# A change to a kernel

A Trainium2 kernel in Tile. Each change is traced through the code before it is run; then its result is given, and at the end why.

## The inputs

From the reference program:

~~~python
D_MODEL = 2048
BATCH = 1
SEQ = 128
DEPTH = 2
DEC_BATCH = 1
DEC_SEQ = 128
PAST_LEN = 128
GRID_W = 64
N_MIXERS = 2
N_HYENA = (DEPTH + 1) // 2
N_RET = DEPTH // 2
D_FF = 4 * D_MODEL
EPS = 1e-6
HYENA_ORDER = 2
FILTER_BANDS = 16
FILTER_EMB = 1 + 2 * FILTER_BANDS
FILTER_WIDTH = 64
DECAY_FAST_PCT = 0.3
DECAY_SLOW_PCT = 1.5
DECAY_TARGET = 1e-2
MIN_DECAY = math.log(DECAY_TARGET) / DECAY_SLOW_PCT
MAX_DECAY = math.log(DECAY_TARGET) / DECAY_FAST_PCT
RET_HEADS = 8
RET_DK = D_MODEL // RET_HEADS
RET_DV = 2 * D_MODEL // RET_HEADS
RET_CHUNK = 128
ROPE_BASE = 10000.0
kernel_name = "hyena_retnet_prefix_dit_step"
~~~

The reference program's inputs, by name, type and shape:

~~~text
x_prompt: float32 [1, 128, 2048]
x_sample: float32 [1, 128, 2048]
state_ret: float32 [1, 1, 2, 8, 256, 512]
c: float32 [1, 2048]
c_ctx: float32 [2048]
w_ada: float32 [2, 2048, 12288]
b_ada: float32 [2, 12288]
norm_g: float32 [2, 2, 2048]
final_g: float32 [2048]
hy_w_in: float32 [1, 2048, 6144]
hy_b_in: float32 [1, 6144]
hy_conv_w: float32 [1, 3, 6144]
hy_conv_b: float32 [1, 6144]
hy_f_w1: float32 [1, 33, 64]
hy_f_b1: float32 [1, 64]
hy_f_w2: float32 [1, 64, 64]
hy_f_b2: float32 [1, 64]
hy_f_w3: float32 [1, 64, 64]
hy_f_b3: float32 [1, 64]
hy_f_freq: float32 [1, 3, 64]
hy_f_wout: float32 [1, 64, 8192]
hy_f_skip: float32 [1, 2, 2048]
hy_w_out: float32 [1, 2048, 2048]
hy_b_out: float32 [1, 2048]
ret_w_qkvg: float32 [1, 2048, 12288]
ret_decay: float32 [1, 2, 8]
ret_gn_g: float32 [1, 4096]
ret_w_o: float32 [1, 4096, 2048]
mlp_w1: float32 [2, 2048, 8192]
mlp_w2: float32 [2, 8192, 2048]
~~~

## The kernel

This version passes the check below. Parts that the changes do not touch are left out, as marked.

~~~python
import math
from collections import deque
from contextlib import ExitStack
import numpy as np
import concourse.bass as bass
import concourse.tile as tile
from concourse import mybir
from concourse._compat import with_exitstack
F32 = mybir.dt.float32
F32R = mybir.dt.float32r
AF = mybir.ActivationFunctionType
ALU = mybir.AluOpType
PSUM = bass.MemoryType.PSUM
P = 128
D = 2048
KT = 16
EPS = 1e-6
LOOK = 3
# ... lines 19 to 30 stand in the diff
_HC = {"ident": 0, "ones": 128, "C": 256, "nS": 384, "C1": 512, "S": 640, "Ci": 768, "nSi": 896}
NHC = 1024
_RC = {"cos": 0, "sin": 128, "q0": 256, "q1": 384, "kcol": 512, "dpos": 514, "dneg": 642, "mlow": 770, "mup": 898}
NRC = 1026
NRK = 514
class _Late:
    pool = None
    def tile(self, *a, **k):
        return self.pool.tile(*a, **k)
@with_exitstack
def hybrid_trunk_kernel(ctx: ExitStack, tc, a):
    nc = tc.nc
    V, S, T, G = nc.vector, nc.scalar, nc.tensor, nc.gpsimd
    ctx.enter_context(tc.manual_schedule())
    per = ctx.enter_context(tc.tile_pool(name="per", bufs=1))
    rawp = ctx.enter_context(tc.tile_pool(name="raw", bufs=NRAW))
    splp = ctx.enter_context(tc.tile_pool(name="spl", bufs=LOOK + 1))
    hp = ctx.enter_context(tc.tile_pool(name="hp", bufs=8))
    nrm = ctx.enter_context(tc.tile_pool(name="nrm", bufs=1))
    adap = ctx.enter_context(tc.tile_pool(name="adap", bufs=1))
# ... lines 51 to 57 stand in the diff
        o = _COLS[name][0] + i
        return cols[:, o:o + n]
    def hcm(name):
        o = _HC[name]
        return hc[0][:, o:o + 128] if o < 256 else hc[1][:, o - 256:o - 128]
# ... lines 63 to 74 left out
    modT = [per.tile([P, 6, KT, 2], F32, name=f"mod{l}") for l in range(2)]
    Amod = [per.tile([P, 2, KT, 2], F32, name=f"amod{l}") for l in range(2)]
    gbo = per.tile([P, KT, 2], F32, name="gbo")
# ... lines 78 to 103 stand in the diff
    def used(k):
        uses[k] -= 1
        if uses[k] == 0:
            del raws[k]
            stream["live"] -= 1
            dma_more()
    def ada_finish(l, v, half, ps):
        ks = slice(8 * half, 8 * half + 8)
        tr = nrm.tile([P, 8, 32], F32, tag="adatr", name="adatr")
        V.transpose(out=tr.rearrange("p k m -> p (k m)"), in_=ps)
        V.tensor_tensor(
            out=modT[l][:, v, ks], in0=tr[:, :, 0:2],
            in1=col("b_ada", l * 96 + v * 16 + 8 * half, 8).unsqueeze(2).broadcast_to([P, 8, 2]), op=ALU.add)
# ... lines 117 to 133 left out
    def ada_state_of(u):
# ... lines 135 to 138 left out
        st_ = ada_state[k]
        st_["left"] -= 1
        return st_
    def ada_mm(st_, lhsT, rhs, last):
        if "ps" not in st_:
            st_["ps"] = pside.tile([P, 256], F32, tag="s", name="ada_ps")
# ... lines 145 to 165 left out
    def ada_pe(u):
        st_ = ada_state_of(u)
# ... lines 168 to 172 left out
    def ada_dve(u):
        st_ = ada_state_of(u)
        _, l, v, half, i, k, r = u
        w = raws[u[1:5]].rearrange("p (k c) -> p k c", k=2)
        kt = 2 * i + k
        if "acc" not in st_:
            while sums:
                sums.popleft()()
            st_["acc"] = adap.tile([P, 2, 1024], F32, tag="adaacc", name="adaacc")
        acc = st_["acc"][:, r]
# ... lines 183 to 185 left out
        else:
            V.tensor_scalar(out=acc, in0=w[:, k], scalar1=sc, scalar2=None, op0=ALU.mult)
            st_[r] = True
        used(u[1:5])
        ada_done(u, st_)
    def consume():
        if stream["unit"] >= len(plan):
            return False
        dma_more()
        if plan[stream["unit"]] is None:
            stream["unit"] += 1
            return True
        u = plan[stream["unit"]]
        stream["unit"] += 1
        if u[0] == "ap":
            ada_pe(u)
            return True
# ... lines 203 to 218 stand in the diff
        n = len(pending)
        while pending and (n or every):
            n -= 1
            more = pending.popleft()()
            if callable(more):
                pending.append(more)
    def at(delay, f):
        clock["seq"] += 1
        side.append((clock["step"] + delay, clock["seq"], f))
        side.sort(key=lambda e: e[:2])
    def run_one():
        side.pop(0)[2]()
    def tick():
        clock["step"] += 1
        while side and side[0][0] <= clock["step"]:
            run_one()
# ... lines 235 to 242 stand in the diff
        wh, wl = w
# ... lines 244 to 280 stand in the diff
        accs = [pacc.tile([P, 512], F32, tag="acc", name="accv") for _ in range(2)]
        for i in range(8):
            while not ready:
                consume()
            _, wh, wl = ready.popleft()
            wh, wl = (w.rearrange("p (k c) n -> p k (c n)", k=2) for w in (wh, wl))
            for k in range(2):
                x = act(2 * i + k)
                first, last = i == 0 and k == 0, i == 7 and k == 1
                for r in range(2):
                    hi, lo = (x[:, o + r * 128:o + (r + 1) * 128] for o in (0, 256))
                    T.matmul(accs[r], hi, wh[:, k, :], start=first, stop=False)
                    T.matmul(accs[r], hi, wl[:, k, :], start=False, stop=False)
                    T.matmul(accs[r], lo, wh[:, k, :], start=False, stop=last)
            top_up()
            flush()
            if i == 7:
                pending.append(lambda: ev(accs))
            tick()
    def fill():
# ... lines 301 to 307 stand in the diff
        t = nrm.tile([P, 1], F32, tag="warm", name="warm")
        S.activation(out=t, in_=eps, func=func)
    def residual(l, vec, j, acc, last):
        x = x_of(j)
        for r in range(2):
            V.scalar_tensor_tensor(out=x[:, r * 128:(r + 1) * 128], in0=acc[:, r * 128:(r + 1) * 128],
                                   scalar=modT[l][:, vec, j, r:r + 1], in1=x[:, r * 128:(r + 1) * 128],
                                   op0=ALU.mult, op1=ALU.add)
        if last:
            square(j)
    def square(j):
        if j == 0:
            sq_acc[0] = nrm.tile([P, 256], F32, tag="sqacc", name="sqacc")
            S.activation(out=sq_acc[0], in_=x_of(0), func=AF.Square)
            return
        sq = nrm.tile([P, 256], F32, tag="sq", name="sq")
        if j == 15:
            V.tensor_tensor(out=sq, in0=x_of(j), in1=x_of(j), op=ALU.mult)
        else:
            S.activation(out=sq, in_=x_of(j), func=AF.Square)
        if j < 15:
            V.tensor_tensor(out=sq_acc[0], in0=sq_acc[0], in1=sq, op=ALU.add)
        else:
            sq_acc.append(sq)
    def rstd_a():
        ps = pside.tile([P, 2], F32, tag="s", name="ms_ps")
        sqs = [sq_acc[0], sq_acc.pop()]
        for r in range(2):
            for i, sq in enumerate(sqs):
                T.matmul(ps[:, r:r + 1], sq[:, r * 128:(r + 1) * 128], hcm("ones")[:, 0:1],
                         start=(i == 0), stop=(i == 1))
        rt = nrm.tile([P, 2], F32, tag="rt", name="rt")
        S.activation(out=rt, in_=ps, func=AF.Sqrt, bias=eps)
        V.reciprocal(rt, rt)
        dg = nrm.tile([P, 2, 128], F32, tag="dg", name="dg")
        for r in range(2):
            V.tensor_scalar(out=dg[:, r], in0=hcm("ident"), scalar1=rt[:, r:r + 1], scalar2=float(D),
                            op0=ALU.mult, op1=ALU.mult)
        return dg
    def rstd_b(dg):
        rp = pside.tile([P, 256], F32, tag="s", name="rstd_ps")
        T.matmul(rp, hcm("ones"), dg.rearrange("p r t -> p (r t)"), start=True, stop=True)
        return rp
    def rstd_of():
        return rstd_b(rstd_a())
    def norm_mod(l, h, pool):
        fill()
# ... lines 355 to 371 stand in the diff
                for r in range(2):
                    sc, sh = Amod[l][:, h, kt, r:r + 1], modT[l][:, 3 * h, kt, r:r + 1]
                    o, x = h32[:, k, r * 128:(r + 1) * 128], t[:, k, r * 128:(r + 1) * 128]
                    if (k, r) != (1, 1):
                        S.activation(out=o, in_=x, func=AF.Identity, scale=sc, bias=sh)
# ... lines 377 to 396 stand in the diff
    hy_in = []
    for b in range(8):
        hy_in += [part * 16 + 2 * b + i for part in range(3) for i in range(2)]
    def ws(name, idx, n, n_half):
        return [("w",) + idx(t, h) for t, h in order(n, n_half)]
    def full(name, *lead):
        return lambda t, h: ((name,) + lead + (t,), h)
    def weave(main, extra, head=0, tail=0):
        span, m = main[head:len(main) - tail], len(extra)
        out, j = main[:head], 0
        n, i = sum(u[1][0] != "w_o" for u in span), 0
        for u in span:
            out.append(u)
            i += u[1][0] != "w_o"
            while j < m and (j + 1) * n <= (i + 1) * m:
                out.append(extra[j])
                j += 1
        return out + extra[j:] + main[len(main) - tail:]
    def ada(l, vs, n_pe, lead=0):
        out = []
        for half in range(2):
            for v in vs:
                for i in range(8):
                    if (i + 1) * n_pe // 8 > i * n_pe // 8 or (half == 0 and v == vs[0] and i < lead):
                        out.append(("ap", l, v, half, i))
                    else:
                        out += [("ad", l, v, half, i, k, r) for k in range(2) for r in range(2)]
                if n_pe < 8:
                    out += [None] * 4
        return out
    def mlp_plan(l):
        out = []
        for q in range(4):
            out += ws("w1", lambda t, h: (("w1", l, 16 * q + t), h), 16, 2)
            out += ws("w2", lambda t, h: (("w2", l, q, t), h), 16, 2)
# ... lines 432 to 435 left out
    for h in range(8):
        for lo, n in ((0, 4), (4, 4), (8, 4)):
            if lo == 4:
                ret_plan[h > 2] += [("w", ("w_qkvg", h, 4 + i // 2), i % 2) for i in range(8)]
            else:
                ret_plan[h > 2] += ws("w_qkvg", lambda t, hf: (("w_qkvg", h, lo + t), hf), n, 2)
# ... lines 442 to 461 stand in the diff
        V.tensor_scalar(out=e[1], in0=e[0], scalar1=2.0, scalar2=None, op0=ALU.add)
        V.reciprocal(e[1], e[1])
        V.tensor_tensor(out=e[1], in0=e[1], in1=e[0], op=ALU.mult)
        V.tensor_tensor(out=e[2], in0=e[1], in1=e[1], op=ALU.mult)
        V.memset(e[3], 1.0 / 19.0)
        for m in range(8, -1, -1):
            V.tensor_tensor(out=e[3], in0=e[3], in1=e[2], op=ALU.mult)
            V.tensor_scalar(out=e[3], in0=e[3], scalar1=1.0 / (2 * m + 1), scalar2=None, op0=ALU.add)
        V.tensor_tensor(out=e[3], in0=e[3], in1=e[1], op=ALU.mult)
        V.tensor_scalar(out=e[0], in0=dec, scalar1=0.0, scalar2=None, op0=ALU.min)
        V.scalar_tensor_tensor(out=lg, in0=e[3], scalar=-2.0, in1=e[0], op0=ALU.mult, op1=ALU.add)
        for d in range(2):
            S.activation(out=kdec[:, 8 * d:8 * d + 8], in_=lg[:, 8 * d:8 * d + 8], func=AF.Exp,
                         scale=kcol[:, d:d + 1])
    with ExitStack() as hy:
        up = hy.enter_context(tc.tile_pool(name="hy_u", bufs=8))
        hyc = hy.enter_context(tc.tile_pool(name="hy_c", bufs=1))
        hc[1] = hyc.tile([P, NHC - 256], F32, name="hc1")
        spec = [up.tile([P, 2, 2, 256], F32, tag="u", name="spec") for _ in range(8)]
# ... lines 481 to 498 stand in the diff
        freq = fs[0:64, 320:323]
        fbias = fs[0:64, 323:326]
        V.tensor_tensor(out=fb[0:64], in0=freq, in1=fbias, op=ALU.mult)
        hcur = [featT]
        def sin_layer(i):
            ps = pside.tile([P, 512], F32, tag="s", name="f_ps")
            T.matmul(ps[0:64, 0:128], wmat[i], hcur[0], start=True, stop=True)
            arg = fl.tile([P, 128], F32, tag="arg", name="arg")
            S.activation(out=arg[0:64], in_=ps[0:64, 0:128], func=AF.Identity, scale=freq[:, i:i + 1],
                         bias=fb[0:64, i:i + 1])
            n = fl.tile([P, 128], F32, tag="nn", name="nn")
            V.tensor_scalar(out=n[0:64], in0=arg[0:64], scalar1=1.0 / (2 * math.pi), scalar2=12582912.0,
                            op0=ALU.mult, op1=ALU.add)
            V.tensor_scalar(out=n[0:64], in0=n[0:64], scalar1=-12582912.0, scalar2=None, op0=ALU.add)
            c1 = 6.28125
            c2 = float(np.float32(np.round((2 * math.pi - c1) * 2 ** 20) / 2 ** 20))
            c3 = 2 * math.pi - c1 - c2
            for cc in (c1, c2, c3):
                V.scalar_tensor_tensor(out=arg[0:64], in0=n[0:64], scalar=-cc, in1=arg[0:64],
                                       op0=ALU.mult, op1=ALU.add)
            V.tensor_scalar(out=arg[0:64], in0=arg[0:64], scalar1=PI_SAFE, scalar2=-PI_SAFE,
                            op0=ALU.min, op1=ALU.max)
# ... lines 521 to 526 stand in the diff
            T.matmul(ps, h3[0:65, :], wf[0:65, :], start=True, stop=True)
            ft = fl.tile([P, 2, 256], F32, tag="ft", name="ft", bufs=2)
            V.tensor_tensor(out=ft, in0=ps.rearrange("p (d c) -> p d c", d=2),
                            in1=win[:, 256 * b:256 * b + 256].unsqueeze(1).broadcast_to([P, 2, 256]),
                            op=ALU.mult)
            return ft
        def filt_b(b, o, ft):
            ps = pside.tile([P, 2, 256], F32, tag="s", name="k_ps")
            T.matmul(ps[:, 0, :], hcm("C"), ft[:, 0, :], start=True, stop=False)
            T.matmul(ps[:, 0, :], hcm("C1"), ft[:, 1, :], start=False, stop=True)
# ... lines 537 to 556 stand in the diff
            rs0["r"] = rstd_b(rs0["d"])
# ... lines 558 to 590 stand in the diff
            hs.pool = hy.enter_context(tc.tile_pool(name="hy_s", bufs=1))
            for i in range(NPJ):
                t = hs.tile([P, 2, 130], F32, name=f"pj{i}")
                G.memset(t[:, :, 0:1], 0.0)
                G.memset(t[:, :, 129:130], 0.0)
                pjs.append(t)
# ... lines 597 to 601 left out
        def hy_evac(b, part, i, acc, idx):
            n = part * 16 + 2 * b + i
            if part == 0 and i == 0:
                xbs[b] = hs.tile([P, 3, 2, 2, 128], F32, tag="xb", name="xb", bufs=2)
            pj = pjs[idx % NPJ]
            S.activation(out=pj[:, :, 1:129], in_=acc.rearrange("p (r t) -> p r t", r=2), func=AF.Identity,
# ... lines 608 to 618 left out
        def hy_queue(b):
# ... lines 620 to 643 left out
            def inv(o):
                ps = pside.tile([P, 2, 2, 128], F32, tag="s", name="y_ps")
                ya, yb = st["y"]
                for i in range(2):
                    for r in range(2):
                        T.matmul(ps[:, i, r, :], ya[:, r, 128 * i:128 * i + 128], hcm("Ci"), start=True, stop=False)
                        T.matmul(ps[:, i, r, :], yb[:, r, 128 * i:128 * i + 128], hcm("nSi"), start=False, stop=True)
                z = hs.tile([P, 2, 2, 128], F32, tag="z", name="z", bufs=1)
                V.tensor_tensor(out=z, in0=ps, in1=xb[:, 1 + o], op=ALU.mult)
                st["src"] = z
            def fin():
                z = up.tile([P, 2, 512], F32R, tag="u", name="zt")
                src = st["src"].rearrange("p i r t -> p i (r t)")
                S.copy(z[:, :, 0:256], src)
                V.tensor_tensor(out=z[:, :, 256:512], in0=src, in1=z[:, :, 0:256].bitcast(F32), op=ALU.subtract)
                zt[b] = z
            for delay, f in ((2, tr), (3, lambda: fwd(0)), (6, lambda: inv(0)), (8, tr), (9, lambda: fwd(1)),
                             (12, lambda: (inv(1), fin()))):
                at(delay, f)
        evs = []
        for b in range(8):
            for part in range(3):
# ... lines 666 to 672 stand in the diff
            while k // 2 not in zt:
                run_one()
            return zt[k // 2][:, k % 2, :]
        gemm(zact, 2, [lambda acc, j=j: out_evac(j, acc) for j in range(16)])
        flush(True)
    def mlp(l):
        with ExitStack() as es:
            up = es.enter_context(tc.tile_pool(name=f"mlp_u{l}", bufs=9))
            act, mid = norm_mod(l, 1, up)
            ms = es.enter_context(tc.tile_pool(name=f"mlp_s{l}", bufs=2))
            ma = es.enter_context(tc.tile_pool(name=f"mlp_m{l}", bufs=1))
            mT = [ma.tile([P, 2, 256], F32, name=f"mT{i}") for i in range(8)]
            for q in range(4):
                us = {}
                def evac(j, acc):
# ... lines 688 to 690 left out
                    S.activation(out=r, in_=acc, func=AF.Relu)
# ... lines 692 to 694 left out
                def evac2(j, acc):
                    m = mT[j // 2][:, j % 2]
                    if q == 0:
                        S.copy(m, acc)
                    else:
                        V.tensor_tensor(out=m, in0=m, in1=acc, op=ALU.add)
                    if q == 3:
                        residual(l, 5, j, m, True)
                        if l == 1:
                            S.activation(out=x_of(j), in_=x_of(j), func=AF.Copy, scale=col("final_g", j))
                gemm(act, 2, [lambda acc, j=j: evac(j, acc) for j in range(16)], mid)
                mid = None
# ... lines 707 to 712 stand in the diff
        act, mid = norm_mod(1, 0, up)
        rs = es.enter_context(tc.tile_pool(name="ret_s", bufs=1))
        rc = rs.tile([P, NRK], F32, name="rc")
        nc.gpsimd.dma_start(out=rc, in_=a["rc"][:, 0:NRK])
        def rcm(name, n=128):
            return rc[:, _RC[name]:_RC[name] + n]
        dm = rs.tile([P, 8, 128], F32, name="dm")
        rm = up.tile([P, 1024], F32, tag="u", name="rm")
        nc.gpsimd.dma_start(out=rm[:, 0:512], in_=a["rc"][:, NRK:NRC])
        def decay_mask(h):
            dt_ = up.tile([P, 1024], F32, tag="u", name="dmt")
            t = [dt_[:, 128 * d:128 * d + 128] for d in range(2)]
            for d in range(2):
                S.activation(out=t[d], in_=rm[:, 128 * d:128 * d + 128], func=AF.Exp,
                             scale=lg[:, 8 * d + h:8 * d + h + 1])
# ... lines 728 to 734 left out
        def q_decays(h):
            qdec[h] = rs.tile([P, 2, 2, 128], F32, tag="qdec", name="qdec")
            for g in range(2):
                for d in range(2):
                    S.activation(out=qdec[h][:, g, d], in_=rcm("q0" if d == 0 else "q1"), func=AF.Exp,
                                 scale=lg[:, 8 * d + h + g:8 * d + h + g + 1])
# ... lines 741 to 887 left out
    rstd = rstd_of()
    with tc.tile_pool(name="fin", bufs=4) as fp:
# ... lines 890 to 894 left out
def _consts():
# ... lines 896 to 898 left out
    hc = np.zeros((128, NHC), f)
# ... lines 900 to 905 left out
    rc = np.zeros((128, NRC), f)
    rows, colsp = np.floor(n / 64), np.mod(n, 64)
    inv = (10000.0 ** (-np.arange(64, dtype=np.float32) / np.float32(64))).astype(f)
    ra = np.concatenate([rows.astype(f)[:, None] * inv, colsp.astype(f)[:, None] * inv], axis=-1)
    diff = n[None, :] - n[:, None]
    for k, m in (("cos", np.cos(ra.astype(np.float64)).T), ("sin", np.sin(ra.astype(np.float64)).T),
                 ("dpos", np.maximum(diff, 0)), ("dneg", np.maximum(-diff, 0)), ("mlow", diff >= 0),
                 ("mup", diff <= 0), ("q0", np.broadcast_to(n + 1, (128, 128))),
                 ("q1", np.broadcast_to(128 - n, (128, 128)))):
        rc[:, _RC[k]:_RC[k] + 128] = m
    rc[:, _RC["kcol"]] = 127 - n
    rc[:, _RC["kcol"] + 1] = n
    pos = np.arange(128, dtype=f)
    t = pos / f(128)
    om = f(2.0 * math.pi) * pos / f(128)
    bands = np.linspace(1e-4, 15, 16, dtype=f)
    an = om[:, None] * bands[None, :]
# ... lines 923 to 930 stand in the diff
        k // (128 * kc), n // 128, 128, kc * 128)
def _colv(v):
# ... lines 933 to 939 stand in the diff
    cols = np.concatenate([
# ... lines 941 to 947 stand in the diff
    fs[:, 192:256] = d["hy_f_w2"][0]
    fs[:, 256:320] = d["hy_f_w3"][0]
    fs[:, 320:323] = d["hy_f_freq"][0].T
    fs[:, 323] = d["hy_f_b1"][0]
    fs[:, 324] = d["hy_f_b2"][0]
    fs[:, 325] = d["hy_f_b3"][0]
    fs[0, 326] = 1.0
    fw = np.zeros((65, 2, 8, 2, 256), f)
    fw[0:64] = d["hy_f_wout"][0].reshape(64, 2, 2, 8, 256).transpose(0, 1, 3, 2, 4)
    fw[64, :, :, 0, :] = d["hy_f_skip"][0].reshape(2, 8, 256)
    qkvg = d["ret_w_qkvg"][0]
    q, k = (qkvg[:, o:o + D].reshape(D, 8, 128, 2).transpose(1, 3, 0, 2) for o in (0, D))
    g = qkvg[:, 4 * D:].reshape(D, 8, 4, 128).transpose(1, 2, 0, 3)
    k, q, g = (w.reshape(8, -1, 16, 128, 128).transpose(0, 1, 3, 2, 4).reshape(8, -1, 128, 2048) for w in (k, q, g))
    v = qkvg[:, 2 * D:4 * D].reshape(4, 4, 128, 8, 512).transpose(3, 0, 2, 1, 4).reshape(8, 4, 128, 2048)
    w = np.concatenate([k, q, v, g], axis=1)
# ... lines 964 to 970 stand in the diff
        "hy_w_in": _tiles(d["hy_w_in"][0], 16)[0], "hy_w_out": _tiles(d["hy_w_out"][0], 16)[0],
        "w_qkvg": w, "w_o": w_o, "state": st,
        "w1": np.stack([_tiles(d["mlp_w1"][l], 16)[0] for l in range(2)]),
        "w2": np.stack([_tiles(d["mlp_w2"][l], 16) for l in range(2)]),
    }
    return {n: np.ascontiguousarray(v) for n, v in out.items()}
_OUTS = {"y": (128, 4096), "new_state": (8, 2, 2, 128, 512)}
def kernel(**inputs):
# ... lines 979 to 982 left out
    a = {n: nc.dram_tensor(n, v.shape, mybir.dt.from_np(v.dtype), kind="ExternalInput").ap() for n, v in arrays.items()}
# ... lines 984 to 991 left out
~~~

## The check

Each version is built for the chip and then run in the instruction-level simulator with its race detector on. The run must end, and the outputs must be finite and agree with the reference within bounds. A version can fail by a data race, a semaphore race, a deadlock, NaN or inf, wrong values, a read of memory that it has not written, or a refusal by the build. The simulator fills memory that was never written with NaN and refuses most reads of bytes that still belong to an earlier tile. Tile gives a tile its slot at its first write; tiles of one tag take their slots in the order in which the code first writes them, while other ready work may be reordered; a deadlock over slots is found when the kernel is built.

## Change 1, to the kernel above

~~~diff
--- before.py
+++ after.py
@@ -19,12 +19,15 @@
 NRAW = 5
 LEAD = 3
 FILL = 3
-START_W = 30
+NORM_SEQ = ("a0 c a1 a2 s c a3 s c w a4 s c a5 s c".split(), "a6 s w w c a7 s c s c s w".split())
+FIRST = 6
+FIRST_AT = 21
+LAST = 3
 PI_SAFE = 3.1415925
 _COLS = {}
 _n = 0
 for _name, _cnt in (("b_in", 48), ("taps", 144), ("conv_b", 48), ("b_out", 16), ("norm_g", 64),
-                    ("final_g", 16), ("gn_g", 32), ("b_ada", 192), ("c", 32), ("decay", 16)):
+                    ("final_g", 16), ("gn_g", 32), ("b_ada", 192), ("c", 32), ("decay", 16), ("t", 1)):
     _COLS[_name] = (_n, _cnt)
     _n += _cnt
 NCOL = _n
@@ -51,7 +54,7 @@
     pacc = ctx.enter_context(tc.tile_pool(name="pacc", bufs=3, space=PSUM))
     pside = ctx.enter_context(tc.tile_pool(name="pside", bufs=5, space=PSUM))
     cols = per.tile([P, NCOL], F32, name="cols")
-    S.dma_start(out=cols, in_=a["cols"])
+    nc.sync.dma_start(out=cols, in_=a["cols"])
     hc = [per.tile([P, 256], F32, name="hc"), None]
     xT = [per.tile([P, 2, 256], F32, name=f"xT{i}") for i in range(8)]
     def col(name, i, n=1):
@@ -78,26 +81,37 @@
     plan = []
     loads = []
     sums = deque()
-    stream = {"dma": 0, "unit": 0, "live": 0}
+    stream = {"dma": 0, "unit": 0, "live": 0, "look": LOOK}
     raws = {}
     uses = {}
     ready = deque()
     ada_state = {}
+    halved = set()
+    def key(u):
+        if u[0] != "w":
+            return u[1:5]
+        return (u[1], u[2]) if u[1] in halved else u[1]
     def close_plan():
         seen = set()
         for u in plan:
             if u is None:
                 continue
-            k = u[1] if u[0] == "w" else u[1:5]
+            k = key(u)
             uses[k] = uses.get(k, 0) + 1
             if k not in seen:
                 seen.add(k)
-                loads.append((k, a[k[0]][k[1:]] if u[0] == "w" else a["w_ada"][k]))
+                if u[0] != "w":
+                    src = a["w_ada"][k]
+                else:
+                    src = a[u[1][0]][u[1][1:]]
+                    if u[1] in halved:
+                        src = src[:, 1024 * u[2]:1024 * u[2] + 1024]
+                loads.append((k, src))
     def dma_more():
         while stream["dma"] < len(loads) and stream["live"] < NRAW:
             k, src = loads[stream["dma"]]
             t = rawp.tile([P, 2048], F32, tag="raw", name="raw")
-            nc.sync.dma_start(out=t, in_=src)
+            nc.sync.dma_start(out=t[:, 0:src.shape[-1]], in_=src)
             raws[k] = t
             stream["dma"] += 1
             stream["live"] += 1
@@ -203,16 +217,18 @@
         if u[0] == "ad":
             ada_dve(u)
             return True
-        src = raws[u[1]][:, 1024 * u[2]:1024 * u[2] + 1024]
+        o = 0 if u[1] in halved else 1024 * u[2]
+        src = raws[key(u)][:, o:o + 1024]
         wh = splp.tile([P, 8, 128], F32R, tag="wh", name="wh")
         wl = splp.tile([P, 8, 128], F32R, tag="wl", name="wl")
         whf = wh.rearrange("p k c -> p (k c)")
         S.copy(whf, src)
         V.tensor_tensor(out=wl.rearrange("p k c -> p (k c)"), in0=src, in1=whf.bitcast(F32), op=ALU.subtract)
         ready.append((u, wh, wl))
-        used(u[1])
+        used(key(u))
         return True
     pending = deque()
+    made, high = deque(), deque()
     side = []
     clock = {"step": 0, "seq": 0}
     def flush(every=False):
@@ -235,8 +251,8 @@
     def drain_side():
         while side:
             run_one()
-    def order(n, n_half):
-        lead = min(LEAD, n) if n_half > 1 else 0
+    def order(n, n_half, lead=LEAD):
+        lead = min(lead, n) if n_half > 1 else 0
         return ([(t, h) for h in range(n_half) for t in range(lead)]
                 + [(t, h) for t in range(lead, n) for h in range(n_half)])
     def products(acc, w, x, first, last):
@@ -244,37 +260,67 @@
         T.matmul(acc, wh, x[:, 0:256], start=first, stop=False)
         T.matmul(acc, wh, x[:, 256:512], start=False, stop=False)
         T.matmul(acc, wl, x[:, 0:256], start=False, stop=last)
-    def gemm(act, n_half, evacs, mid=None, quarter=None):
-        accs = {}
-        todo = order(len(evacs), n_half)
-        def next_w():
-            while not ready:
-                consume()
-            return ready.popleft()[1:]
+    def next_w():
+        while not ready:
+            consume()
+        return ready.popleft()[1:]
+    def gemm(act, n_half, evacs, mid=None, first=None, clear=None):
+        accs, opens = {}, {}
+        todo = order(len(evacs), n_half, FIRST if first else LEAD)
+        def open_acc(t):
+            opens.setdefault(t, True)
+            if first is None or t >= FIRST:
+                accs[t] = pacc.tile([P, 256], F32, tag="acc", name="acc")
+            elif t < FIRST // 2:
+                bank = pacc.tile([P, 512], F32, tag="acc", name="acc2")
+                clear(bank)
+                accs[t], accs[t + FIRST // 2] = bank[:, 0:256], bank[:, 256:512]
+                opens[t] = opens[t + FIRST // 2] = False
+        def done(t):
+            pending.append(lambda ev=evacs[t], acc=accs.pop(t): ev(acc))
         def step(t, hf):
             if hf == 0:
-                accs[t] = pacc.tile([P, 256], F32, tag="acc", name="acc")
+                open_acc(t)
             wh, wl = next_w()
             for k in range(8):
                 products(accs[t], (wh[:, k, :], wl[:, k, :]), act(hf * 8 + k),
-                         hf == 0 and k == 0, hf == n_half - 1 and k == 7)
+                         hf == 0 and k == 0 and opens[t], hf == n_half - 1 and k == 7)
             top_up()
             flush()
             if hf == n_half - 1:
-                pending.append(lambda ev=evacs[t], acc=accs.pop(t): ev(acc))
+                if t - FIRST // 2 in accs:
+                    done(t - FIRST // 2)
+                done(t)
             tick()
-        if mid is not None:
-            group, todo = todo[:LEAD], todo[LEAD:]
-            ws_ = []
-            for t, _ in group:
-                accs[t] = pacc.tile([P, 256], F32, tag="acc", name="acc")
-                ws_.append(next_w())
+        def group(hf):
+            ws_ = [(t, next_w()) for t in range(LEAD)]
+            if hf == 0:
+                for t, _ in ws_:
+                    open_acc(t)
             for k in range(8):
-                if k == 4 and quarter is not None:
-                    quarter()
-                for (t, _), (wh, wl) in zip(group, ws_):
-                    products(accs[t], (wh[:, k, :], wl[:, k, :]), act(k), k == 0, False)
+                for t, (wh, wl) in ws_:
+                    products(accs[t], (wh[:, k, :], wl[:, k, :]), act(hf * 8 + k), hf == 0 and k == 0,
+                             hf == n_half - 1 and k == 7 and clear is None)
+        if first is not None:
+            for t, hf in todo[:FIRST]:
+                first(t)
+                step(t, hf)
             mid()
+            group(1)
+            top_up()
+            todo = todo[FIRST + LEAD:]
+        elif mid is not None:
+            todo = todo[LEAD:]
+            group(0)
+            mid()
+            group(1)
+            for t in range(LEAD):
+                done(t)
+                flush()
+                if len(ready) < LOOK:
+                    consume()
+                tick()
+            todo = todo[LEAD:]
         for t, hf in todo:
             step(t, hf)
     def gemm_v(act, ev):
@@ -301,7 +347,7 @@
         if stream["unit"] < len(plan) and plan[stream["unit"]] is not None and plan[stream["unit"]][0] == "ap":
             consume()
     def top_up():
-        while len(ready) < LOOK and consume():
+        while len(ready) < stream["look"] and consume():
             pass
     sq_acc = [None]
     def warm(func):
@@ -355,17 +401,17 @@
         dg = rstd_a()
         fill()
         rstd = rstd_b(dg)
-        fill()
+        for _ in range(FILL):
+            fill()
         tiles = []
-        norm_tiles(l, h, rstd, pool, range(4), tiles, lambda i: consume() if i == 2 else None)
+        norm_tiles(l, h, rstd, pool, NORM_SEQ[0], tiles)
         def mid():
-            norm_tiles(l, h, rstd, pool, range(4, 8), tiles)
-            top_up()
+            norm_tiles(l, h, rstd, pool, NORM_SEQ[1], tiles)
         return (lambda k: tiles[k // 2][:, k % 2, :]), mid
-    def norm_tiles(l, h, rstd, nt, idx, tiles, between=None):
+    def norm_tiles(l, h, rstd, nt, seq, tiles, small=False):
         def stage_a(i):
-            both = nt.tile([P, 2, 2, 256], F32, tag="u", name="nt")
-            t, h32 = both[:, 0], both[:, 1]
+            t = h32 = nt.tile([P, 2, 256], F32, tag="nt", name="nt") if small else \
+                nt.tile([P, 2, 512], F32, tag="u", name="nt")[:, :, 0:256]
             V.tensor_tensor(out=t, in0=xT[i], in1=rstd.unsqueeze(1).broadcast_to([P, 2, 256]), op=ALU.mult)
             for k in range(2):
                 kt = 2 * i + k
@@ -377,20 +423,22 @@
                     else:
                         V.tensor_scalar(out=o, in0=x, scalar1=sc, scalar2=sh, op0=ALU.mult, op1=ALU.add)
             return h32
-        def stage_b(h32):
+        def stage_c(h32):
             ht = hp.tile([P, 2, 512], F32R, tag="h", name="ht")
             S.copy(ht[:, :, 0:256], h32)
+            return h32, ht
+        def stage_s(h32, ht):
             V.tensor_tensor(out=ht[:, :, 256:512], in0=h32, in1=ht[:, :, 0:256].bitcast(F32), op=ALU.subtract)
             tiles.append(ht)
-        prev = None
-        for i in idx:
-            cur = stage_a(i)
-            if prev is not None:
-                stage_b(prev)
-                if between is not None:
-                    between(i)
-            prev = cur
-        stage_b(prev)
+        for step in seq:
+            if step == "w":
+                consume()
+            elif step[0] == "a":
+                made.append(stage_a(int(step[1])))
+            elif step == "c":
+                high.append(stage_c(made.popleft()))
+            else:
+                stage_s(*high.popleft())
     def split_to(dst, src):
         S.copy(dst[:, 0:256], src)
         return lambda: V.tensor_tensor(out=dst[:, 256:512], in0=src, in1=dst[:, 0:256].bitcast(F32), op=ALU.subtract)
@@ -442,20 +490,30 @@
         if h in (2, 4, 7):
             ret_plan[1] += wo_plan(h // 2 - 1)
     ret_plan[1] += wo_plan(3)
-    first = ws("hy_w_in", lambda t, h: (("hy_w_in", hy_in[t]), h), 48, 2)
+    halved.update(("hy_w_in", hy_in[t]) for t in range(FIRST))
+    first = [("w", ("hy_w_in", hy_in[t]), h) for t, h in order(48, 2, FIRST)]
     start = ada(0, (0, 1), 8)
-    plan += start[:START_W] + first[:LEAD] + start[START_W:]
-    plan += weave(first[LEAD:] + ws("hy_w_out", full("hy_w_out"), 16, 2), ada(0, (2, 3, 4), 5), 8, 24)
+    n = 0
+    for i, u in enumerate(start):
+        if i == len(start) - LAST:
+            plan += first[n:FIRST + LEAD]
+            n = FIRST
+        plan.append(u)
+        while n < min(FIRST, (i - FIRST_AT) // 2 + 2):
+            plan.append(first[n])
+            n += 1
+    plan += weave(first[FIRST + LEAD:] + ws("hy_w_out", full("hy_w_out"), 16, 2), ada(0, (2, 3, 4), 5), 8, 24)
     for main, extra, tail in ((mlp_plan(0), ada(0, (5,), 0, FILL) + ada(1, (0, 1), 0), 16),
                               (ret_plan[0], ada(1, (2,), 4, FILL), 8), (ret_plan[1], ada(1, (3, 4), 0), 16),
                               (mlp_plan(1), ada(1, (5,), 0, FILL), 48)):
         n = FILL if main is not ret_plan[1] else 0
+        halved.update(u[1] for u in main[:LEAD if n else 0])
         plan += main[:LEAD if n else 0] + extra[:n] + weave(main[LEAD if n else 0:], extra[n:], 8 if n else 0, tail)
     close_plan()
     lg = per.tile([P, 16], F32, name="lg")
     kdec = per.tile([P, 16], F32, name="kdec")
-    def log_decays(pool):
-        e = [pool.tile([P, 16], F32, name=f"lge{i}") for i in range(4)]
+    def log_decays():
+        e = [nrm.tile([P, 16], F32, name=f"lge{i}") for i in range(4)]
         dec = col("decay", 0, 16)
         S.activation(out=e[0], in_=dec, func=AF.Abs)
         S.activation(out=e[0], in_=e[0], func=AF.Exp, scale=-1.0)
@@ -481,18 +539,30 @@
         fls = ExitStack()
         fl = fls.enter_context(tc.tile_pool(name="flt", bufs=1))
         fs = fl.tile([P, 326], F32, name="fs")
-        S.dma_start(out=fs[0:64, :], in_=a["fsmall"][:, 0:326])
+        nc.sync.dma_start(out=fs[0:64, :], in_=a["fsmall"][:, 0:326])
         win = fl.tile([P, D], F32, name="win")
+        nc.sync.dma_start(out=win[0:1, :], in_=a["deltas"])
         h3 = fl.tile([P, 128], F32, name="h3")
         S.dma_start(out=h3[64:65, :], in_=a["fsmall"][0:1, 326:454])
         S.dma_start(out=hc[0], in_=a["hc"][:, 0:256])
+        fts, wfs = {}, {}
+        blocks = [(b, o) for b in range(8) for o in range(2)]
+        def wload(i):
+            if i < 16:
+                b, o = blocks[i]
+                wfs[b, o] = fl.tile([P, 512], F32, tag="wf", name="wf", bufs=3)
+                nc.gpsimd.dma_start(out=wfs[b, o][0:65, :], in_=a["f_wout"][:, o, b])
         G.dma_start(out=hc[1], in_=a["hc"][:, 256:NHC])
-        G.dma_start(out=win, in_=a["window"])
+        for i in range(2):
+            wload(i)
         for i in range(8):
             G.dma_start(out=xT[i], in_=a["x"][:, 512 * i:512 * i + 512].rearrange("p (k n) -> p k n", k=2))
         G.dma_start(out=kcol, in_=a["rc"][:, _RC["kcol"]:_RC["kcol"] + 2])
         S.activation(out=cact.rearrange("p k r -> p (k r)"), in_=col("c", 0, 32), func=AF.Silu)
         V.tensor_copy(cpad[:, :, 0:2], cact)
+        row1 = fl.tile([P, 2 * P], F32, name="row1")
+        V.memset(row1[0:1, 0:P], 1.0)
+        V.memset(row1[0:1, P:], 0.0)
         fb = fl.tile([P, 3], F32, name="fb")
         featT = fs[0:33, 0:128]
         wmat = [fs[0:33, 128:192], fs[0:64, 192:256], fs[0:64, 256:320]]
@@ -521,6 +591,10 @@
             dst = h3 if i == 2 else fl.tile([P, 128], F32, tag=f"hf{i}", name="hf")
             S.activation(out=dst[0:64], in_=arg[0:64], func=AF.Sin)
             hcur[0] = dst[0:65] if i == 2 else dst[0:64]
+        def window(q):
+            ps = pside.tile([P, 512], F32, tag="s", name="f_ps")
+            T.matmul(ps, row1[0:1, 0:P], win[0:1, 512 * q:512 * q + 512], start=True, stop=True)
+            S.activation(out=win[:, 512 * q:512 * q + 512], in_=ps, func=AF.Exp, scale=col("t", 0))
         def filt_a(b, o):
             wf = wfs.pop((b, o))
             ps = pside.tile([P, 512], F32, tag="s", name="f_ps")
@@ -537,20 +611,10 @@
             T.matmul(ps[:, 1, :], hcm("nS"), ft[:, 0, :], start=True, stop=False)
             T.matmul(ps[:, 1, :], hcm("S"), ft[:, 1, :], start=False, stop=True)
             S.copy(spec[b][:, o], ps)
-        fts, wfs = {}, {}
-        blocks = [(b, o) for b in range(8) for o in range(2)]
-        def wload(i):
-            if i < 16:
-                b, o = blocks[i]
-                wfs[b, o] = fl.tile([P, 512], F32, tag="wf", name="wf", bufs=3)
-                nc.gpsimd.dma_start(out=wfs[b, o][0:65, :], in_=a["f_wout"][:, o, b])
-        for i in range(2):
-            wload(i)
         rs0 = {}
         def fstep(i):
             wload(i + 2)
-            if i < 16:
-                fts[i] = filt_a(*blocks[i])
+            fts[i] = filt_a(*blocks[i])
             if i >= 1:
                 filt_b(*blocks[i - 1], fts.pop(i - 1))
         def rstd0():
@@ -558,33 +622,59 @@
             keep = fl.tile([P, 256], F32, name="rstd0")
             V.tensor_copy(keep, rs0["r"])
             rs0["r"] = keep
-        todo = deque()
-        todo += [lambda i=i: sin_layer(i) for i in range(3)]
-        todo += [lambda i=i: fstep(i) for i in range(4)]
-        todo += [lambda i=i: (fstep(4 + i), [square(4 * i + j) for j in range(4)]) for i in range(4)]
-        todo += [lambda: rs0.update(d=rstd_a()), lambda: fstep(8), rstd0, lambda: fstep(9)]
-        for i in range(4):
-            todo += [lambda i=i: norm_tiles(0, 0, rs0["r"], nt, [i], h0)]
-            todo += [lambda i=i: fstep(10 + 2 * i), lambda i=i: fstep(11 + 2 * i)][:2 if i < 3 else 1]
-        todo += [lambda: log_decays(fl)]
         h0 = []
         es = ExitStack()
-        nt = es.enter_context(tc.tile_pool(name="nt0", bufs=2))
-        while stream["unit"] < START_W + LEAD:
-            if stream["unit"] == 16:
-                while len(todo) > 12:
-                    todo.popleft()()
+        nt = es.enter_context(tc.tile_pool(name="nt0", bufs=4))
+        steps = iter([lambda i=i: fstep(i) for i in range(15)]
+                     + [lambda: fts.update({15: filt_a(*blocks[15])})]
+                     + [lambda i=i: filt_b(*blocks[i], fts.pop(i)) for i in (14, 15)])
+        def filters(n=1):
+            for _ in range(n):
+                for f in steps:
+                    f()
+                    break
+        sin_layer(0)
+        for u in range(16):
+            if u == 0:
+                for q in range(4):
+                    window(q)
             consume()
-            if todo and (stream["unit"] < 16 and stream["unit"] % 3 != 1 and len(todo) > 12 or stream["unit"] >= 16):
-                todo.popleft()()
-        while todo:
-            todo.popleft()()
-        def last_vectors():
-            while stream["unit"] < 32 + LEAD:
+            if u in (0, 2):
+                sin_layer(1 + u // 2)
+            if u >= 4 and u % 3 != 1:
+                filters()
+            if 5 <= u < 9:
+                for j in range(4):
+                    square(4 * (u - 5) + j)
+            if u == 11:
+                rs0["d"] = rstd_a()
+            if u == 13:
+                rstd0()
+        for st_ in ("a0", "a1 c", "a2 s c", "a3 s c", "s c s"):
+            norm_tiles(0, 0, rs0["r"], nt, st_.split(), h0, True)
+            if st_ not in ("a0", "s c s"):
                 consume()
+                filters()
+        stream["look"] = 2
+        def clear_bank(bank):
+            T.matmul(bank, row1[0:1, P:], win[0:1, 0:512], start=True, stop=False)
+        def ahead(t):
+            if 0 < t < FIRST - 2:
+                filters()
+            if t == FIRST - 2:
+                stream["look"] = 1
+            if t == FIRST - 1:
+                stream["look"] = 0
+                end = 32 + FIRST + LEAD
+                while stream["unit"] < end:
+                    consume()
+                    if end - LAST <= stream["unit"] < end - LAST + 3:
+                        filters()
+                norm_tiles(0, 0, rs0["r"], nt, "a4 c a5 a6 s c a7 s c s c s".split(), h0, True)
+                filters(17)
         def mid0():
-            norm_tiles(0, 0, rs0["r"], nt, range(4, 8), h0)
-            top_up()
+            consume()
+            stream["look"] = LOOK
             warm(AF.Sqrt)
             es.close()
             fls.close()
@@ -666,7 +756,7 @@
                 for i in range(2):
                     idx = len(evs)
                     evs.append(lambda acc, b=b, part=part, i=i, idx=idx: hy_evac(b, part, i, acc, idx))
-        gemm(lambda k: h0[k // 2][:, k % 2, :], 2, evs, mid0, last_vectors)
+        gemm(lambda k: h0[k // 2][:, k % 2, :], 2, evs, mid0, ahead, clear_bank)
         def out_evac(j, acc):
             residual(0, 2, j, acc, True)
         def zact(k):
@@ -707,6 +797,7 @@
                 gemm(lambda k: us[k // 2][:, k % 2, :], 2, [lambda acc, j=j: evac2(j, acc) for j in range(16)])
                 flush(True)
             drain_side()
+    at(40, log_decays)
     mlp(0)
     with ExitStack() as es:
         up = es.enter_context(tc.tile_pool(name="ret_u", bufs=6))
@@ -923,8 +1014,7 @@
     feat = np.concatenate([t[:, None], np.cos(an), -np.sin(an)], axis=-1).astype(f)
     mn, mx = math.log(1e-2) / 1.5, math.log(1e-2) / 0.3
     deltas = np.abs(np.linspace(mn, mx, D, dtype=f))
-    window = np.exp(-t[:, None] * deltas[None, :]).astype(f)
-    return hc, rc, feat, window
+    return hc, rc, feat, deltas[None, :], -t[:, None]
 def _tiles(w, kc):
     k, n = w.shape
     return w.reshape(k // (128 * kc), kc, 128, n // 128, 128).transpose(0, 3, 2, 1, 4).reshape(
@@ -933,7 +1023,7 @@
     return np.asarray(v).reshape(-1, 128).T
 def _pack(i):
     f = np.float32
-    hc, rc, feat, window = _consts()
+    hc, rc, feat, deltas, ntime = _consts()
     d = {k: np.asarray(v) for k, v in i.items()}
     x = np.concatenate([d["x_prompt"][0], d["x_sample"][0]], axis=0)
     c2 = np.concatenate([d["c_ctx"].reshape(1, D), d["c"].reshape(1, D)], axis=0)
@@ -941,7 +1031,7 @@
         _colv(d["hy_b_in"]), _colv(d["hy_conv_w"]), _colv(d["hy_conv_b"]), _colv(d["hy_b_out"]), _colv(d["norm_g"]),
         _colv(d["final_g"]), _colv(d["ret_gn_g"]), _colv(d["b_ada"]),
         c2.reshape(2, 16, 128).transpose(2, 1, 0).reshape(128, 32),
-        np.broadcast_to(d["ret_decay"].reshape(1, 16), (128, 16))], axis=1)
+        np.broadcast_to(d["ret_decay"].reshape(1, 16), (128, 16)), ntime], axis=1)
     fs = np.zeros((64, 454), f)
     fs[0:33, 0:128] = feat.T
     fs[0:33, 128:192] = d["hy_f_w1"][0]
@@ -964,7 +1054,7 @@
     w_o = d["ret_w_o"][0].reshape(4, 8, 128, 8, 2, 128).transpose(0, 3, 2, 4, 1, 5).reshape(4, 8, 128, 2048)
     st = d["state_ret"].reshape(2, 8, 128, 2, 512).transpose(1, 2, 0, 3, 4).reshape(8, 128, 2, 1024)
     out = {
-        "cols": cols, "hc": hc, "rc": rc, "window": window, "fsmall": fs, "f_wout": fw.reshape(65, 2, 8, 512),
+        "cols": cols, "hc": hc, "rc": rc, "deltas": deltas, "fsmall": fs, "f_wout": fw.reshape(65, 2, 8, 512),
         "x": x.reshape(256, 16, 128).transpose(2, 1, 0).reshape(128, 4096),
         "w_ada": d["w_ada"].reshape(2, 8, 2, 128, 6, 2, 8, 4, 32).transpose(0, 4, 5, 1, 3, 2, 7, 6, 8).reshape(
             2, 6, 2, 8, 128, 2048),
~~~

### Trace

1. Hunks in order.
- Constants: `START_W` is replaced by `NORM_SEQ`, `FIRST = 6`, `FIRST_AT = 21`, `LAST = 3`. `_COLS` gains `("t", 1)`, one column.
- The `cols` load moves to `nc.sync`.
- `halved`/`key(u)` alter the load keys, `raws`, and the width of the raw DMA (1024 or 2048). `consume` reads through them.
- `made`, `high` queues are new. `order` takes a lead. `gemm` gets `open_acc`, `done`, `group`, `first`, `clear`; tag `acc` may hold two accumulators in one PSUM bank.
- `top_up` obeys `stream["look"]`. `norm_mod` does more fills, and `norm_tiles` follows token strings and works in place.
- The plan of the start is interleaved anew; `halved` also takes the leads of three later plans.
- `log_decays` uses `nrm` and runs by `at(40, ...)`.
- `win` is built on chip from `a["deltas"]`; `row1` is new.
- The start is rescheduled: `filters`, `ahead`, `clear_bank`, `mid0`. The host packs `deltas` and `ntime`.

2. New column. `"t"` comes last in `_COLS` and `ntime` [128,1] last in the concatenation, so `col("t", 0)` is -t. `deltas[None, :]` is [1, 2048], the shape of `win[0:1, :]`.

3. Is `win` written before it is read? The DMA writes row 0. `window(q)` multiplies `row1[0:1, 0:P]` (ones, K=1, M=128) by `win[0:1, 512q:...]`, giving one 512-column fp32 bank. The activation then overwrites all rows of that quarter with Exp(-t*delta). The four calls touch disjoint quarters and finish at u = 0; the first `filt_a` comes at u = 5. Every byte read was written.

4. Load keys. Are halves loaded twice, or consumed under another name? `halved` is filled before `close_plan`. A halved weight has keys (name, 0) and (name, 1), one use each. `consume` takes offset 0 of a tile filled to column 1024 and reads exactly 1024. Non-halved keys have two uses and full tiles. Ada keys stay `u[1:5]`. `used(key(u))` frees the right entry.

5. Start plan by hand. `start` has 32 "ap" units. The while adds `first[0]` after i = 19, since (-2)//2+2 = 1, then `first[1]` at i = 21, [2] at 23, [3] at 25, [4] at 27. At i = 29, `first[5:9]` goes in ahead of u29, u30, u31. The total is 41, equal to `end = 32 + 6 + 3`. `weave` continues from `first[9:]`, which is (3,1), (4,1), (5,1), (6,0): no unit is lost.

6. Norm order at the start. Sixteen units finish half 0 of both vectors, which kt 0 to 7 need. Squares run at u = 5..8, `rstd_a` at 11, `rstd0` at 13, so `rs0["r"]` exists. The five strings run a0; a1 c0; a2 s0 c1; a3 s1 c2; s2 c3 s3. `h0` has four tiles and both queues are empty. Does the finishing of a vector need a later consume? `ada_done` is left out, but the old `quarter()` was likewise followed by norm tiles with no consume between.

7. Weight slots, 4 per tag. The unit counter is 19 at the gemm. Step 0 consumes u19, w0 and pops it; `top_up` to 2 reaches unit 27 with w1, w2. Step 1 ends at 30, step 2 at 33, step 3 at 35, holding w4, w5. `ahead(4)` sets look 1 and step 4 pops w4. `ahead(5)` consumes units 35..40, so ready holds w5..w8: exactly four, and the matmuls that free w4's slot are already issued. Step 5 pops w5; `mid0` consumes unit 41, again four. No slot waits on a later instruction.

8. Filters. There are 18 steps. Calls: u = 5, 6, 8, 9, 11, 12, 14, 15 give 8; the norm loop 3; t = 1, 2, 3 give 3; units 38, 39, 40 give 3; `filters(17)` takes the last. `ft` has two buffers, and at most two adjacent blocks, such as 14 and 15, live together. `wload(15)` comes from fstep 13, with three buffers. All end before `fls.close()`.

9. Shared bank. Would a start flag destroy a neighbour? The Trainium skill's PSUM page says that `first_mm` clears the whole 2 KiB bank's bits, and a later matmul without it adds where bits are set. `clear_bank` writes 512 columns of 0 times finite `win` with start=True, setting every bit. `opens[t] = opens[t + 3] = False` makes all products of t = 0..5 start=False. They therefore add onto zero. K=1 and M=128 cover all four quadrants.

10. Stop flags. In `group(1)`, `clear is None` is false, so t = 0, 1, 2 never stop; t = 3, 4, 5 do, in the same bank, before any read. That page says `last_mm` has no effect on hardware. How the simulator treats the missing stop on columns 0:256 is not printed; the bank's last matmul does carry one.

11. Accumulator release. Three banks are open. Step (3,1) queues evacs 0 and 3; the flush in (4,1) issues them, and (5,1) issues 1 and 4. Tile 6 opens after that and takes bank 0. Tile 7 opens two steps later. No cycle. No PE write to bank 0 remains when it is evacuated.

12. Evac order is now 0, 3, 1, 4, 2, 5. `xbs[0]` is made at idx 0, first. `pjs[idx % NPJ]` matters: idx 3 is written directly after idx 0, possibly before idx 0's continuation runs. With NPJ of 2 or 4 the slots differ; with 3 they would coincide. NPJ and lines 608 to 618 are left out, so this stays an open risk.

13. `ahead(5)` norm string: a4 c a5 a6 s c a7 s c s c s gives tiles 4..7 in order after unit 41, so half 1 is complete. `nt0` has four 2 KiB buffers against two of 4 KiB: equal space. `clear_bank` reads `row1` and `win` only at t = 0..2, before the pool closes.

14. Later norms. `NORM_SEQ[0]` finishes tiles 0..3, leaving 4 in `high` and 5 in `made`; group(0) reads only act(0..7). `NORM_SEQ[1]` finishes 4..7 in order. Ready: 3, plus one "w" = 4; group(0) pops 3; three "w" give 4; group(1) pops 3. It fits the four slots. The order has six lead steps, and both `todo[LEAD:]` cuts remove them.

15. In the retention part, two `u` tiles now live across `rm`, out of six. With `rm` and a6 that makes four; a7 follows the split of tile 4. It fits as far as the printed lines show, if masks are transient.

16. `log_decays` runs at the 40th tick inside `mlp(0)`, which has 128; outside `log_decays`, `lg` is first read in retention. `nrm` grows by four 64-byte tiles before padding. Small.

17. Forecast. No certain fault was met. The riskiest new access is the shared accumulator bank, closed by `opens[t] = opens[t + FIRST // 2] = False` together with the zero matmul. Left over are the `pj` reuse (wrong values) and the simulator's handling of the missing stop. A pass is the more likely result.

Verdict before the run: it passes the check (chance of passing: 75 in 100).

### Result

The version passed the check.

## Why change 1 passed

A near version deadlocked:

~~~text
DeadlockException: Deadlock detected!
Tile wh_1057 (needed by I-1059, InstTensorCopy from kernel.py::223) is waiting for a slot of tag 'wh' (without tag= or offset=, a tile's tag is its name) of pool 'spl' (bufs=4); all of that tag's slots are held by wh_1009, wh_1027, wh_1042, wh_969.
Tile raw_1061 (needed by I-1062, InstDMACopy from kernel.py::112) is waiting for a slot of tag 'raw' (without tag= or offset=, a tile's tag is its name) of pool 'raw' (bufs=5); all of that tag's slots are held by raw_1013, raw_1031, raw_1046, raw_963, raw_973.
If the tiles on a line above must be live at the same time, raise bufs= for their tag or give some of them another tag.
[cut]
~~~

From that version to this one (the hunks that bear on the fault; 19 others are left out):

~~~diff
--- before.py
+++ after.py
@@ -20,11 +20,13 @@
 LEAD = 3
 FILL = 3
+NORM_SEQ = ("a0 c a1 a2 s c a3 s c w a4 s c a5 s c".split(), "a6 s w w c a7 s c s c s w".split())
 FIRST = 6
-FIRST_AT = 18
+FIRST_AT = 21
+LAST = 3
 PI_SAFE = 3.1415925
 _COLS = {}
 _n = 0
 for _name, _cnt in (("b_in", 48), ("taps", 144), ("conv_b", 48), ("b_out", 16), ("norm_g", 64),
-                    ("final_g", 16), ("gn_g", 32), ("b_ada", 192), ("c", 32), ("decay", 16)):
+                    ("final_g", 16), ("gn_g", 32), ("b_ada", 192), ("c", 32), ("decay", 16), ("t", 1)):
     _COLS[_name] = (_n, _cnt)
     _n += _cnt
@@ -415,18 +424,20 @@
                         V.tensor_scalar(out=o, in0=x, scalar1=sc, scalar2=sh, op0=ALU.mult, op1=ALU.add)
             return h32
-        def stage_b(h32):
+        def stage_c(h32):
             ht = hp.tile([P, 2, 512], F32R, tag="h", name="ht")
             S.copy(ht[:, :, 0:256], h32)
+            return h32, ht
+        def stage_s(h32, ht):
             V.tensor_tensor(out=ht[:, :, 256:512], in0=h32, in1=ht[:, :, 0:256].bitcast(F32), op=ALU.subtract)
             tiles.append(ht)
-        made = deque()
-        for i in idx:
-            made.append(stage_a(i))
-            if len(made) > skew:
-                stage_b(made.popleft())
-            if between is not None:
-                between(i)
-        while made:
-            stage_b(made.popleft())
+        for step in seq:
+            if step == "w":
+                consume()
+            elif step[0] == "a":
+                made.append(stage_a(int(step[1])))
+            elif step == "c":
+                high.append(stage_c(made.popleft()))
+            else:
+                stage_s(*high.popleft())
     def split_to(dst, src):
         S.copy(dst[:, 0:256], src)
@@ -485,13 +496,17 @@
     n = 0
     for i, u in enumerate(start):
+        if i == len(start) - LAST:
+            plan += first[n:FIRST + LEAD]
+            n = FIRST
         plan.append(u)
         while n < min(FIRST, (i - FIRST_AT) // 2 + 2):
             plan.append(first[n])
             n += 1
-    plan += weave(first[FIRST:] + ws("hy_w_out", full("hy_w_out"), 16, 2), ada(0, (2, 3, 4), 5), 8, 24)
+    plan += weave(first[FIRST + LEAD:] + ws("hy_w_out", full("hy_w_out"), 16, 2), ada(0, (2, 3, 4), 5), 8, 24)
     for main, extra, tail in ((mlp_plan(0), ada(0, (5,), 0, FILL) + ada(1, (0, 1), 0), 16),
                               (ret_plan[0], ada(1, (2,), 4, FILL), 8), (ret_plan[1], ada(1, (3, 4), 0), 16),
                               (mlp_plan(1), ada(1, (5,), 0, FILL), 48)):
         n = FILL if main is not ret_plan[1] else 0
+        halved.update(u[1] for u in main[:LEAD if n else 0])
         plan += main[:LEAD if n else 0] + extra[:n] + weave(main[LEAD if n else 0:], extra[n:], 8 if n else 0, tail)
     close_plan()
@@ -625,16 +651,29 @@
             if u == 13:
                 rstd0()
-        norm_tiles(0, 0, rs0["r"], nt, range(4), h0, lambda i: (consume(), filters()) if i else None, True)
+        for st_ in ("a0", "a1 c", "a2 s c", "a3 s c", "s c s"):
+            norm_tiles(0, 0, rs0["r"], nt, st_.split(), h0, True)
+            if st_ not in ("a0", "s c s"):
+                consume()
+                filters()
         stream["look"] = 2
+        def clear_bank(bank):
+            T.matmul(bank, row1[0:1, P:], win[0:1, 0:512], start=True, stop=False)
         def ahead(t):
-            if t:
+            if 0 < t < FIRST - 2:
                 filters()
+            if t == FIRST - 2:
+                stream["look"] = 1
+            if t == FIRST - 1:
+                stream["look"] = 0
+                end = 32 + FIRST + LEAD
+                while stream["unit"] < end:
+                    consume()
+                    if end - LAST <= stream["unit"] < end - LAST + 3:
+                        filters()
+                norm_tiles(0, 0, rs0["r"], nt, "a4 c a5 a6 s c a7 s c s c s".split(), h0, True)
+                filters(17)
         def mid0():
-            while stream["unit"] < 32 + FIRST:
-                consume()
+            consume()
             stream["look"] = LOOK
-            norm_tiles(0, 0, rs0["r"], nt, range(4, 8), h0, lambda i: consume() if i > 4 else None, True, 2)
-            top_up()
-            filters(17)
             warm(AF.Sqrt)
             es.close()
~~~

The easiest place to break is the handover from half 0 to half 1 in the first gemm: `spl` gives `wh` four slots (`LOOK + 1`), and only issued matmuls free them.

In the near version `look` stayed at 2, so ready held w6 and w7 after step 5. `mid0` then ran `consume() if i > 4` for i = 5, 6, 7, splitting w8, w9 and w10 before `group(1)`. That makes five live tiles: the message shows wh_969, wh_1009, wh_1027 and wh_1042 holding every slot while wh_1057 waits. The pairing with w6..w10 is likely, as the message does not name the weights. The last S.copy calls of the norm tiles follow the blocked copy, and `group(1)` needs them, so nothing frees a slot. The raw line is likely a consequence.

Now `stream["look"] = 1`, then 0, and `end = 32 + FIRST + LEAD` stop ready at w5..w8, whose w8 needs only w4's matmuls. All eight norm tiles are issued before step 5. Step 5 pops w5, and `mid0` has a single `consume()` for w9: four again, waiting only on step 5's already issued matmuls.

The deciding rule, that a tile waits until a slot of its tag is released, comes from the message and `bufs=LOOK + 1`.

On a chip. No chip run of this version is shown, and a pass in the simulator leaves that open.

The trace in hindsight. The forecast was right. Step 7 decided it: its counts recount correctly (unit 27 after step 0, then 30, 33, 35, 41, and never more than four weight tiles needed at once), and it is the place where the near version broke.

Step 16 is false: "inside `mlp(0)`, which has 128". Four q rounds, two gemms each, 32 steps each make 256; the first gemm's six lead steps give three ticks, so 253. The conclusion survives.

The result settles, for the simulator only, the `pj` reuse left open in step 12 and the missing stop in step 10. Steps 6, 12 and 15 rested on left-out lines; step 14's starting count of three was asserted without a trace.

To carry over. When a change moves weight prefetch ahead of the matmuls that release it, count the tiles split but not yet multiplied at the handover against `bufs`, and check that the matmuls that free a slot need nothing queued behind the waiting copy.
